# A change to a kernel

A Trainium2 kernel in raw Bass. Each change is traced through the code before it is run; then its result is given, and at the end why.

## The inputs

From the reference program:

~~~python
D_MODEL = 1024
BATCH = 1
SEQ = 256
DEPTH = 1
N_META = 16
ATTN_HEADS = 4
ATTN_HEAD_DIM = 64
ATTN_VALUE_DIM = 2 * ATTN_HEAD_DIM
ATTN_WIDTH = ATTN_HEADS * ATTN_VALUE_DIM
CONV_WIDTH = D_MODEL - ATTN_WIDTH
CONV_K = 3
MIX_WIDTH = ATTN_WIDTH + CONV_WIDTH
IN_PROJ_WIDTH = 3 * ATTN_WIDTH + 3 * CONV_WIDTH
N_EXPERTS = 16
EC_CAPACITY_FACTOR = 2
D_FF_EXPERT = 2 * D_MODEL
ROPE_THETA = 10000.0
Q_BLOCK = 128
NORM_EPS = 1e-6
N_BRANCHES = 4
BRANCH_WIDTH = 512
D_FF = 4 * D_MODEL
DN_HEADS = 4
DN_HEAD_DIM = 128
DN_CONV = 4
DN_CHUNK = 64
MLA_HEADS = 4
MLA_Q_RANK = 256
MLA_KV_RANK = 128
MLA_NOPE = 128
MLA_ROPE = 64
MLA_V = 128
MLA_QK_DIM = MLA_NOPE + MLA_ROPE
SG_GROUPS = 4
SG_GROUP_DIM = 128
SG_CHUNK = 128
FOX_HEADS = 4
FOX_HEAD_DIM = 128
D_IN = sum(IN_SPLITS)
_drawn_inputs = setup_inputs
def setup_inputs(seed=0):
    out = dict(first_inputs(seed))
    for name, value in second_inputs(seed + 1).items():
        if name != "x":
            out[name + "_2"] = value
    return out
def setup_inputs(seed=0):
    import zlib
    import numpy as np
    out = dict(_drawn_inputs(seed))
    spreads = {}
    factors = {'lambda_q1': 8.0,
     'attn_subln_g': 3.729,
     'ffn_norm_g': 3.964,
     'mla_q_norm_g_2': 6.351,
     'mla_kv_norm_g_2': 3.432,
     'mla_qk_q_g_2': 6.075,
     'mla_qk_k_g_2': 6.016,
     'fox_q_norm_g_2': 4.181,
     'fox_k_norm_g_2': 4.613,
     'dn_out_norm_g_2': 3.466,
     'sg_v_norm_g_2': 4.938,
     'sg_b_s_2': 3.411}
    for name, (base, spread) in spreads.items():
        noise = np.random.default_rng([zlib.crc32(name.encode()), seed]).standard_normal(out[name].shape)
        drawn = base * np.exp(spread * noise) if base else spread * noise
        out[name] = __import__('jax').numpy.asarray(drawn.astype(out[name].dtype))
    for name, factor in factors.items():
        out[name] = (out[name] * factor).astype(out[name].dtype)
    return out
~~~

## The kernel

This version passes the check below. Parts that the changes do not touch are left out, as marked.

~~~python
from contextlib import ExitStack
from itertools import cycle
import numpy as np
import concourse.bass as bass
from concourse import mybir
F32 = mybir.dt.float32
F32R = mybir.dt.float32r
I32 = mybir.dt.int32
ALU = mybir.AluOpType
ACT = mybir.ActivationFunctionType
AX = mybir.AxisListType.X
P = 128
D = 1024
L = 272
NM = 16
# ... lines 16 to 18 left out
TT = [(16, 128), (144, 128), (0, 16)]
# ... lines 20 to 32 left out
V_MIXG, V_CONV, V_SUB, V_LAM, V_WR = 0, 8, 20, 21, 277
# ... lines 34 to 79 left out
class Signals:
# ... lines 81 to 89 left out
    def mark(self, name, *event, by=1):
        self.count[name] = self.count.get(name, 0) + by
        if not self.final:
            assert event not in self.value, event
        self.value[event] = (name, self.count[name])
        return self.sem(name), by
    def at(self, *event):
        if not self.final:
            return None, 0
        name, n = self.value[event]
        return self.sem(name), n
    def now(self, name):
        return self.sem(name), self.count.get(name, 0)
# ... lines 103 to 105 left out
    def wait_ge(self, sem, value):
        if sem is not None and self.reached.get(sem.name, 0) < value:
            self.e.wait_ge(sem, value)
            self.reached[sem.name] = value
class Rehearsal:
    def then_inc(self, sem, by):
        return self
# ... lines 113 to 117 left out
    def wait_ge(self, sem, value):
        return self
# ... lines 120 to 125 left out
        before, self.held[bank] = self.held.get(bank), tile
        self.where[tile] = bank
        return before
    def of(self, *tile):
        return self.where.get(tile, 0)
def bc(ap, axis, n):
    a = ap.unsqueeze(axis)
    shape = list(a.shape)
    shape[axis] = n
    return a.broadcast_to(shape)
class Memory:
    def __init__(self, nc):
# ... lines 138 to 141 left out
        self.cst = cst = sb("cst", 0, NCST)
        self.vec = vec = sb("vec", 992, 416)
        self.gbc = sb("gbc", 1408, 1024)
        hx = 2432
        self.H = sb("H", hx, 3072).rearrange("p (t d) -> p t d", t=3)
# ... lines 147 to 152 left out
        self.ident = cst[:, C_ID:C_ID + 128]
# ... lines 154 to 166 left out
        self.ss, self.rs, self.mhalf = small(4), small(4), small(16)
# ... lines 168 to 173 left out
        self.fr = small(16)
# ... lines 175 to 186 left out
        at = [ring0]
# ... lines 188 to 195 left out
        at[0] = ring0 + 2048 * (WH_SLOT + 2)
# ... lines 197 to 208 left out
        at[0] = mix0
        self.qraw, self.t1, self.t2 = take("qraw", 2 * L, 2), take("t1", 2 * L, 2), take("t2", 2 * L, 2)
        at[0] = ar0
        self.XN = take("XN", 3072, 3)
        self.V = sb("V", ar0, 3 * 512).rearrange("p (a b) -> p a b", a=3)
        self.hnT = take("hnT", 8 * L, 8)
        junk0 = at[0]
        self.junk = take("junk", 1024)
        self.hnp = [sb("hnhi", at[0], 8 * L, F32R).rearrange("p (a b) -> p a b", a=8), hnlo]
# ... lines 218 to 223 left out
        at[0] = ar0
# ... lines 225 to 228 left out
        at[0] = ar0 + 6272
# ... lines 230 to 235 left out
        hi = sb("XNhi", xn0, 2048, F32R).rearrange("p (t c) -> p t c", t=2)
        lo = [sb("XNlo0", xn0 + 2048, 1024, F32R), sb("XNlo1", hx + 2048, 1024, F32R)]
        self.XNp = [[hi[:, ti, :] for ti in range(2)], lo]
        at[0] = ring0
# ... lines 240 to 250 left out
        at[0] = raw0 + 1024 * RAW
        KW = take("KW", NK2 + NW2)
        self.KW, self.KT, self.VW = KW, KW[:, 0:NK2], KW[:, NK2:NK2 + NW2]
        at[0] = ring0 + 2048 * WP_SLOT
# ... lines 255 to 316 left out
        at[0] = big0
# ... lines 318 to 324 left out
        at[0] = big0 + 16384 + 4 * 256
        self.rope_q, self.rope_k = take("ropeq", 256, 4, 2), take("ropek", 256, 4, 2)
        self.KR, self.kr_w = take("KR", 128, 2), take("krw", 128, 4)
        self.ZD, self.ZB = take("ZD", 256), take("ZB", 256)
# ... lines 329 to 335 left out
        w, hi, lo = (v.rearrange("p (k c) -> p k c", k=8) for v in (self.ring[i], self.wh[j % 5], self.ring_lo[i]))
# ... lines 337 to 340 left out
        at = (0, 2048, 2048, 0)[i] + m * 256
# ... lines 342 to 356 left out
def pe_program(pe, m, sig, banks):
    e, at, mark = pe.e, sig.at, sig.mark
    PS, ident = m.PS, m.ident
    def room(bank, *tile):
        before = banks.put(bank, *tile)
        if before is not None:
            pe.wait_ge(*at("out", *before))
        return bank
    def idle_run(n, bank, a, b):
# ... lines 366 to 372 stand in the diff
            b = room(2 * ti + half, "hnT1", ti, half)
            pe.wait_ge(*at("xn1", ti))
            for k in range(4):
                c = half * 4 + k
                ins = e.transpose(PS[:, b, k * 128:k * 128 + n], m.XN[0:n, ti, c * 128:c * 128 + 128], ident[0:n, 0:n])
            ins.then_inc(*mark("pe_turn", "in", "hnT1", ti, half))
    def first(j):
        pe.wait_ge(*at("first hi", j))
        pe.wait_ge(*at("first lo", j))
        return m.first_piece(j)[1:]
    def proj(tile, bank, j):
        b = room(bank, *tile)
        hi = m.first_piece(j)[1]
# ... lines 386 to 399 stand in the diff
        pe.wait_ge(*at("out", "kq", n))
        pe.wait_ge(*at("rotm"))
        e.matmul(PS[:, b, 0:L], m.rotm, m.qraw[:, n % 2, :], start=True, stop=True).then_inc(*mark("pe_proj", "in", "rot", n))
    def meta_values():
        c0, n = TT[2]
        b = room(6, "V", 2)
        for i in range(4, 6):
            pe.wait_ge(*at("w", i))
        for k in range(2):
            for g in range(4):
                o = (2 * (g % 2) + k) * 512
                ins = e.matmul(PS[32 * g:32 * g + n, b, :], m.hnT[:, 2 * g + k, c0:c0 + n],
                               m.ring[4 + g // 2][:, o:o + 512], start=(k == 0), stop=(k == 1), tile_position=(0, 32 * g))
        ins.then_inc(*mark("pe_proj", "in", "V", 2))
    def value_piece(p):
        hi, lo = first(8 + p)
        for ti, (c0, n) in enumerate(TT[:2]):
            b = room(6 + ti, "V", ti) if p == 0 else 6 + ti
            for k2 in range(2):
                k = 2 * p + k2
                for q, w in ((0, hi), (1, hi), (0, lo)):
                    ins = e.matmul(PS[:, b, :], m.hnp[q][:, k, c0:c0 + n], w[:, k2, :],
                                   start=(k == 0 and w is hi and q == 0), stop=(k == 7 and w is lo))
            if p == 3:
# ... lines 424 to 430 stand in the diff
    for n in range(8):
        proj(("kq", n), n % 4, n).then_inc(*mark("pe_proj", "in", "kq", n))
        if n == 4:
            meta_values()
        if n > 0:
            rotate(n - 1)
    def scores(u):
        ti, h = divmod(u, 4)
# ... lines 439 to 448 left out
        c0, n = TT[ti]
        for i in range(2):
# ... lines 451 to 455 left out
            e.matmul(PS[0:n, b, 0:L], m.qT[rows, h, c0:c0 + n], m.kT[rows, h, :], start=True, stop=True).then_inc(*mark("pe_attn", "in", "s", u, i))
    def turn_probs(u):
# ... lines 458 to 460 left out
        for kt, (k0, kn) in enumerate(TT):
            ins = e.transpose(PS[0:kn, b, kt * 128:kt * 128 + n], m.Am[0:n, u % 2, k0:k0 + kn], ident[0:n, 0:n])
        ins.then_inc(*mark("pe_attn", "in", "AT", u))
    def values(u):
        ti, h = divmod(u, 4)
        n = TT[ti][1]
# ... lines 467 to 470 left out
        if ti == 2:
            for kt, (k0, kn) in enumerate(TT):
# ... lines 473 to 477 left out
        for kt, (k0, kn) in enumerate(TT):
# ... lines 479 to 481 left out
    def turn_out(ti):
        c0, n = TT[ti]
        b = room(5 if ti < 2 else 4, "oT", ti)
        pe.wait_ge(*at("o normed", ti))
        if ti == 2:
            e.transpose(PS[:, b, 0:128], m.O[:, 2, 0:128], ident).then_inc(*mark("pe_attn", "in", "oT", 2))
            return
        for h in range(4):
            ins = e.transpose(PS[:, b, h * 128:h * 128 + n], m.O[0:n, ti, h * 128:h * 128 + 128], ident[0:n, 0:n])
        ins.then_inc(*mark("pe_attn", "in", "oT", ti))
# ... lines 492 to 499 left out
    for u in range(9):
# ... lines 501 to 506 left out
        if u == 7:
            turn_out(0)
# ... lines 509 to 513 left out
    def out_tile(ti, db, bank):
        c0, n = TT[ti]
        b = room(bank, "wo", ti, db)
        pe.wait_ge(*at("out", "oT", ti))
        for c in range(8):
# ... lines 519 to 523 left out
            ins = e.matmul(PS[0:n, b, :], m.mixT[:, c, c0:c0 + n], w[:, o:o + 512], start=(c == 0), stop=(c == 7))
        ins.then_inc(*mark("pe_out", "in", "wo", ti, db))
    def turn_rows(ti, b0, b1):
        c0, n = TT[ti]
        for half in range(2):
            b = room((b0, b1)[half], "hnT2", ti, half)
            pe.wait_ge(*(at("out", "wo", ti, half) if ti < 2 else at("meta rows")))
            for k in range(4):
                c = half * 4 + k
                ins = e.transpose(PS[:, b, k * 128:k * 128 + n], m.H[0:n, ti, c * 128:c * 128 + 128], ident[0:n, 0:n])
# ... lines 534 to 541 stand in the diff
    for c in range(4):
        for g in range(4):
            ch, db = 4 * (g % 2) + c, g // 2
            w = m.ring[ring_slot(12 + ch // 2)]
            o = (ch % 2) * 1024 + db * 512
            ins = e.matmul(PS[32 * g:32 * g + n, b, :], m.mixT[:, ch, c0:c0 + n], w[:, o:o + 512], start=(c == 0), stop=(c == 3),
# ... lines 548 to 554 left out
    def logits(ti, bank):
        c0, n = TT[ti]
        b = room(bank, "lg", ti)
        pe.wait_ge(*at("router gains"))
        for k in range(8):
            pe.wait_ge(*at("out", "hnT2", ti, k // 4))
            ins = e.matmul(PS[0:n, b, 0:16], m.hnT[:, k, c0:c0 + n], m.wr[:, k, :], start=(k == 0), stop=(k == 7))
# ... lines 562 to 566 left out
    for ti, (c0, n) in enumerate(TT):
        pe.wait_ge(*at("aff", ti))
        ins = e.transpose(PS[0:16, b, c0:c0 + n], m.af[0:n, ti, :], ident[0:n, 0:n])
    ins.then_inc(*mark("pe_out", "in", "affT"))
    b = room(7, "ranksT")
    idle_run(5, 0, ident, m.cst[:, 0:512])
    pe.wait_ge(*at("ranks"))
    for ti, (c0, n) in enumerate(TT[:2]):
        ins = e.transpose(PS[0:n, b, ti * 16:ti * 16 + 16], m.aT[0:16, c0:c0 + n], ident[0:16, 0:16])
    ins.then_inc(*mark("pe_out", "in", "ranksT"))
    misc = cycle((5, 6, 7))
    def gather(c):
        for half in range(2):
            b = room((4, 6)[c % 2] + half, "xg", c, half)
            for ti in range(2):
                pe.wait_ge(*at("xn hi", ti))
                pe.wait_ge(*at("xn lo", ti))
                pe.wait_ge(*at("slots", half, ti))
                for q in range(2):
                    ins = e.matmul(PS[:, b, 0:272], m.XNp[q][ti][:, c * 128:c * 128 + 128], m.S[:, ti, 8 * half:8 * half + 8, :],
                                   start=(ti == 0 and q == 0), stop=(ti == 1 and q == 1))
            ins.then_inc(*mark("pe_moe", "in", "xg", c, half))
# ... lines 589 to 607 left out
    def gates(p):
        b = room(next(misc), "gt", p)
        for ti in range(2):
            pe.wait_ge(*at("gated", p, ti))
            ins = e.transpose(PS[:, b, ti * 128:ti * 128 + 128], m.GA[:, ti, :], ident)
# ... lines 613 to 621 left out
    def turn_hidden(ex):
        for q in range(2):
            b = room(next(misc), "ht", ex, q)
            pe.wait_ge(*at("out", "gu", ex, q, 1))
            for i in range(4):
                ins = e.transpose(PS[:, b, i * 128:i * 128 + 128], m.SL[:, q, i * 128:i * 128 + 128], ident)
# ... lines 628 to 658 left out
    def tile3(b, K, lhs, rhs):
        for k in range(K):
            for q, (p1, p2) in enumerate(PASSES):
# ... lines 662 to 670 left out
    def tile_early(i, bank):
        v = [x.rearrange("p (k c) -> p k c", k=8) for x in piece(P_QKV + i)]
        b = room(bank, "qkv", i)
        for k in range(8):
            pe.wait_ge(*at("early hi", k))
            pe.wait_ge(*at("early lo", k))
            for q, (p1, p2) in enumerate(PASSES):
# ... lines 678 to 680 left out
        hi, lo = (x.rearrange("p (k c) -> p k c", k=8) for x in piece(n))
# ... lines 682 to 699 left out
    for i in range(EARLY):
        tile_early(i, 4 + i % 4).then_inc(*mark("pe_c_proj", "in", "qkv", i))
        if i == 2:
# ... lines 703 to 705 left out
            e.matmul(PS[:, b, 0:256], m.ones, m.ZD, start=True, stop=True).then_inc(*mark("pe_norm", "in", "scales"))
# ... lines 707 to 731 left out
    for ti in range(2):
# ... lines 733 to 756 left out
    for ti in range(2):
        for w, (src, name) in enumerate(((m.N[:, ti, 0:4], "qn"), (m.N[:, ti, 4:8], "kn"), (m.KB[:, ti], "kb"), (m.QD[:, ti], "qd"))):
# ... lines 759 to 762 left out
        for ti in range(2):
# ... lines 764 to 855 left out
    for ti in range(2):
# ... lines 857 to 859 left out
        ti, r0 = c // 2, 64 * (c % 2)
# ... lines 861 to 897 left out
        for ti in range(2):
# ... lines 899 to 908 left out
        for ti in range(2):
# ... lines 910 to 928 left out
        fox, h, ti = UNITS[u]
# ... lines 930 to 944 left out
    def turn_scores(u):
        ti = UNITS[u][2]
        b = room(next(rot), "pt", u)
        pe.wait_ge(*at("probs", u))
        for kt in range(ti + 1):
            ins = e.transpose(PS[:, b, kt * 128:kt * 128 + 128], m.SCs[u % 4][:, kt * 128:kt * 128 + 128], ident)
        ins.then_inc(*mark("pe_attn2", "in", "pt", u))
    def value(u):
        fox, h, ti = UNITS[u]
# ... lines 954 to 995 left out
    def quad(k, last, acts, w, name):
        for db in range(2):
            for ti in range(2):
                b = room(4 + 2 * ti + db, name, ti, db) if k == 0 else 4 + 2 * ti + db
                for q, (p1, p2) in enumerate(PASSES):
# ... lines 1001 to 1011 left out
    for j in range(4):
        b = room(j, "h2", j)
        for k2 in range(2):
            for ti in range(2):
                pe.wait_ge(*at("out", "h2o", ti, j // 2))
                c = 256 * j + 128 * k2
                ins = e.transpose(PS[:, b, 256 * k2 + 128 * ti:256 * k2 + 128 * ti + 128], m.H[:, ti, c:c + 128], ident)
        ins.then_inc(*mark("pe_norm", "in", "h2", j))
    for i in range(32):
        tile_sides(P_FF1 + i, "ff1", i).then_inc(*mark("pe_ff", "in", "ff1", i))
    for i in range(32):
        w = piece(P_FF2 + i)
        pe.wait_ge(*at("ff hi", i))
        pe.wait_ge(*at("ff lo", i))
        quad(i, 31, m.fh, w, "ff2").then_inc(*mark("pe_merge", "in", "ff2", 1, 1) if i == 31 else mark("pe_ff", "ff2 used", i))
# ... lines 1027 to 1036 stand in the diff
    for ti, (c0, n) in enumerate(TT):
        act.wait_ge(*at("x", ti))
        act.wait_ge(*now("act_norm"))
        e.activation(m.junk[0:n, :], H[0:n, ti, :], ACT.Square, accum_out=m.ss[0:n, ti:ti + 1]).then_inc(*mark("act_norm", "ss1", ti))
    def first_hi(j):
        w, hi, lo = m.first_piece(j)
# ... lines 1043 to 1047 left out
        e.copy(hi, w).then_inc(*mark("act_first", "first hi", j))
    def rows_hi(ti):
        c0, n = TT[ti]
        for half in range(2):
            k4 = slice(4 * half, 4 * half + 4)
            act.wait_ge(*at("out", "hnT1", ti, half))
            e.copy(m.hnp[0][:, k4, c0:c0 + n], m.hnT[:, k4, c0:c0 + n]).then_inc(*mark("act_norm", "hn hi", ti, half))
# ... lines 1055 to 1060 left out
    for n in range(8):
# ... lines 1062 to 1068 left out
        if n == 4:
            act.wait_ge(*at("in", "V", 2))
            e.copy(m.V[0:NM, 2, :], PS[96:96 + NM, banks.of("V", 2), :]).then_inc(*mark("act_proj", "V quarter"))
        if n == 3:
            act.wait_ge(*at("angle"))
            e.activation(m.sinN.rearrange("p t c -> p (t c)"), m.rr, ACT.Sin).then_inc(*mark("act_norm", "sin"))
            act.wait_ge(*at("angle cos"))
            e.activation(m.cosN.rearrange("p t c -> p (t c)"), m.kk, ACT.Sin).then_inc(*mark("act_norm", "cos"))
            act.wait_ge(*at("lambda sums"))
            e.activation(m.l3, m.l2, ACT.Exp).then_inc(*mark("act_norm", "lambda exps"))
    for j in range(12, 15):
        first_hi(j)
    def turned_probs(u):
# ... lines 1082 to 1086 left out
        src = PS[:, b, 0:256].rearrange("p (k c) -> p k c", k=2)[:, :, 0:n]
        e.copy(m.AT[:, u % 2, 0:2, 0:n], src).then_inc(*mark("act_attn", "AT half", u))
        e.copy(m.AT[0:NM, u % 2, 2, 0:n], PS[0:NM, b, 256:256 + n]).then_inc(*mark("act_attn", "out", "AT", u))
# ... lines 1090 to 1112 left out
    for ti in range(2):
# ... lines 1114 to 1128 left out
    def square(ti):
        n = TT[ti][1]
        act.wait_ge(*at("in", "conv", 11))
        act.wait_ge(*now("act_out"))
        e.activation(m.junk[0:n, :], H[0:n, ti, :], ACT.Square, accum_out=m.ss[0:n, ti:ti + 1]).then_inc(*mark("act_out", "ss2", ti))
# ... lines 1134 to 1137 left out
    def normed_turned(ti):
        c0, n = TT[ti]
        b = banks.of("hnT2", ti, 0)
        act.wait_ge(*at("in", "hnT2", ti, 0))
        src = PS[:, b, :].rearrange("p (k c) -> p k c", k=4)[:, :, 0:n]
        e.copy(m.hnT[:, 0:4, c0:c0 + n], src).then_inc(*mark("act_out", "out", "hnT2", ti, 0))
# ... lines 1144 to 1151 left out
    for g in range(1, 4):
        e.copy(m.O[0:NM, g - 1, :], PS[32 * g:32 * g + NM, b, :]).then_inc(*mark("act_out", "wo2 quarter", g))
    normed_turned(0)
    act.wait_ge(*at("meta rows"))
# ... lines 1156 to 1161 left out
    for ti in (0, 2, 1):
        c0, n = TT[ti]
# ... lines 1164 to 1171 left out
    e.dma_start(m.gbc, t["gbc"][1]).then_inc(*mark("ld_gbc", "gbc", 1, by=16))
# ... lines 1173 to 1207 left out
    def row_sums(src, c, *event):
        act.wait_ge(*now("act_sums"))
        e.activation(m.JKf, src, ACT.Square, accum_out=c).then_inc(*mark("act_sums", "sums", *event))
    for ti in range(2):
# ... lines 1212 to 1214 left out
    e.dma_start(m.SW, t["sgw"]).then_inc(*mark("ld_sgw", "sgw", by=16))
    for ti in range(2):
        act.wait_ge(*at("hg", ti))
# ... lines 1218 to 1244 left out
        for ti in range(2):
# ... lines 1246 to 1275 left out
    for ti in range(2):
        act.wait_ge(*at("in", "N", ti, 0))
        e.copy(m.N[:, ti, 0:4, :], PS[:, banks.of("N", ti, 0), :].rearrange("p (g c) -> p g c", g=4)).then_inc(*mark("act_gdn", "out", "N", ti, 0))
    for ti in range(2):
# ... lines 1280 to 1289 left out
    def sums(parts, c, *event):
        for g, v in enumerate(parts):
# ... lines 1292 to 1294 left out
            e.activation(m.JK[:, g % 4, 0:v.shape[1]], v, ACT.Square, accum_out=c[:, g:g + 1]).then_inc(*mark("act_sums", *said))
    for ti in range(2):
# ... lines 1297 to 1304 left out
    e.activation(m.JK[:, 0, 0:1], m.eg[:, 0:1], ACT.Gelu_apprx_tanh).then_inc(*mark("act_sums", "table"))
# ... lines 1306 to 1308 left out
    for ti in range(2):
# ... lines 1310 to 1313 left out
    for ti in range(2):
# ... lines 1315 to 1322 left out
    for ti in range(2):
# ... lines 1324 to 1411 left out
        for ti in range(2):
# ... lines 1413 to 1419 left out
        for ti in range(2):
# ... lines 1421 to 1442 left out
        fox, h, ti = UNITS[u]
# ... lines 1444 to 1479 left out
    for ti in range(2):
# ... lines 1481 to 1508 left out
    for k in range(8):
        act.wait_ge(*at("in", "h2", k // 2))
        act.wait_ge(*at("in", "h2o", 1, 1))
        e.mul(m.hT[0][:, k, :], PS[:, banks.of("h2", k // 2), 256 * (k % 2):256 * (k % 2) + 256],
              m.vec[:, V_N2 + k:V_N2 + k + 1]).then_inc(*mark("act_norm2", "h2 hi", k))
# ... lines 1514 to 1516 left out
    for i in range(32):
# ... lines 1518 to 1524 left out
        if i in (4, 6):
            ti = i // 2 - 2
            row_sums(H[:, ti, :], m.fr[:, 8 + ti:9 + ti], "h2", ti)
# ... lines 1528 to 1530 left out
    for db in range(2):
        for ti in range(2):
            act.wait_ge(*at("out", "ff2", ti, db))
            e.dma_start(t["out"][:, ti, db * 512:db * 512 + 512], H[:, ti, db * 512:db * 512 + 512]).then_inc(*mark("st_out", "stored", ti, db, by=16))
# ... lines 1535 to 1554 left out
    if n < P_FF2:
        return "in", "ff1", n - P_FF1
    return "ff2 used", n - P_FF2
def dve_program(dve, m, sig, banks, t):
    e, at, mark, now = dve.e, sig.at, sig.mark, sig.now
    PS, H = m.PS, m.H
# ... lines 1561 to 1590 stand in the diff
    e.tensor_copy(m.posf, m.posi).then_inc(*mark("dve_norm", "posf"))
    dve.wait_ge(*now("dve_norm"))
    e.tensor_tensor(ang.rearrange("p (t c) -> p t c", t=2), bc(m.posf, 2, 32), bc(m.invf, 1, 2), ALU.mult).then_inc(*mark("dve_norm", "ang"))
    dve.wait_ge(*now("dve_norm"))
    e.tensor_scalar(kk, ang, 1.0 / TWO_PI, 12582912.0, ALU.mult, ALU.add).then_inc(*mark("dve_norm", "turns raw"))
    dve.wait_ge(*now("dve_norm"))
    e.tensor_scalar(kk, kk, -12582912.0, None, ALU.add).then_inc(*mark("dve_norm", "turns"))
    for i, (c, src) in enumerate(((C1, ang), (C2, rr), (C3, rr))):
        dve.wait_ge(*now("dve_norm"))
        e.scalar_tensor_tensor(rr, kk, -c, src, ALU.mult, ALU.add).then_inc(*mark("dve_norm", "less turns", i))
    dve.wait_ge(*now("dve_norm"))
    e.tensor_scalar(rr, rr, 3.1415925, -3.1415925, ALU.min, ALU.max).then_inc(*mark("dve_norm", "angle"))
    dve.wait_ge(*now("dve_norm"))
    e.tensor_scalar(kk, rr, TWO_PI / 4, TWO_PI / 2, ALU.add, ALU.is_gt).then_inc(*mark("dve_norm", "over"))
    dve.wait_ge(*now("dve_norm"))
    e.scalar_tensor_tensor(kk, kk, -TWO_PI, rr, ALU.mult, ALU.add).then_inc(*mark("dve_norm", "wrapped"))
    dve.wait_ge(*now("dve_norm"))
    e.tensor_scalar(kk, kk, TWO_PI / 4, 3.1415925, ALU.add, ALU.min).then_inc(*mark("dve_norm", "quarter on"))
    dve.wait_ge(*now("dve_norm"))
    e.tensor_scalar(kk, kk, -3.1415925, None, ALU.max).then_inc(*mark("dve_norm", "angle cos"))
    dve.wait_ge(*at("vec"))
    e.tensor_tensor(m.wr, m.wr, bc(m.cst[:, C_FG:C_FG + 8], 2, 16), ALU.mult).then_inc(*mark("dve_norm", "router gains"))
    e.tensor_tensor(m.g1, m.cst[:, C_GF:C_GF + 8], m.cst[:, C_N1:C_N1 + 8], ALU.mult).then_inc(*mark("dve_norm", "gains"))
    vl = m.vec[:, V_LAM:V_LAM + 256].rearrange("p (i a d) -> p i a d", i=2, a=2)
    lt = m.lt.rearrange("p (i d) -> p i d", i=2)
    e.tensor_tensor(lt, vl[:, :, 0, :], vl[:, :, 1, :], ALU.mult).then_inc(*mark("dve_norm", "lambda products"))
    dve.wait_ge(*now("dve_norm"))
    e.tensor_reduce(m.l2, lt, AX, ALU.add).then_inc(*mark("dve_norm", "lambda sums"))
    def values_sum():
        dve.wait_ge(*at("V quarter"))
        dve.wait_ge(*at("in", "V", 2))
        for g in range(3):
            event = ("out", "V", 2) if g == 2 else ("V sum", g)
            dve.wait_ge(*now("dve_attn"))
            e.tensor_tensor(m.V[0:NM, 2, :], m.V[0:NM, 2, :], PS[32 * g:32 * g + NM, banks.of("V", 2), :], ALU.add).then_inc(*mark("dve_attn", *event))
# ... lines 1626 to 1639 left out
    for n in range(8):
# ... lines 1641 to 1643 left out
        first_lo(n + 4)
    first_lo(12)
# ... lines 1646 to 1649 left out
    first_lo(13)
    def softmax(u):
# ... lines 1652 to 1657 left out
        if u == 0:
            first_lo(14)
        elif u < 8:
            first_lo(16 + u)
# ... lines 1662 to 1669 left out
        e.tensor_scalar(m.Am[0:n, j, :], m.Pm[0:n, j, 1, :], rowl[:, 1:2], None, ALU.mult).then_inc(*mark("dve_attn", "A half", u))
        dve.wait_ge(*now("dve_attn"))
        e.scalar_tensor_tensor(m.Am[0:n, j, :], m.Pm[0:n, j, 0, :], rowr[:, 0:1], m.Am[0:n, j, :], ALU.mult, ALU.add).then_inc(*mark("dve_attn", "A", u))
    def conv(i):
        mo, part = divmod(i, 3)
        j = mo % 2
        def cw(k):
            return m.vec[:, V_CONV + 3 * mo + k:V_CONV + 3 * mo + k + 1]
        src = PS[:, banks.of("conv", i), 0:L]
# ... lines 1679 to 1704 left out
    def out_normed(ti):
        dve.wait_ge(*at("o power", ti))
# ... lines 1707 to 1712 left out
        e.tensor_tensor(o3, o3, bc(sr, 2, 128), ALU.mult).then_inc(*mark("dve_attn", "o normed", ti))
    def out_turned(ti):
        c0, n = TT[ti]
        dve.wait_ge(*at("in", "oT", ti))
        src = PS[:, banks.of("oT", ti), 0:512 if ti < 2 else 128].rearrange("p (h c) -> p h c", h=4)[:, :, 0:n]
        e.tensor_scalar(m.mixT[:, 0:4, c0:c0 + n], src,
                        m.vec[:, V_SUB:V_SUB + 1], 0.8, ALU.mult, ALU.mult).then_inc(*mark("dve_attn", "out", "oT", ti))
    for u in range(9):
        softmax(u)
        if u == 0:
            first_lo(15)
            first_lo(16)
# ... lines 1725 to 1729 left out
        elif u == 7:
            out_turned(0)
# ... lines 1732 to 1736 left out
    out_turned(1)
    out_sums(2)
    out_normed(2)
    def mean(ti):
        n = TT[ti][1]
        dve.wait_ge(*at("ss2", ti))
        e.tensor_scalar(m.rs[0:n, ti:ti + 1], m.ss[0:n, ti:ti + 1], 1.0 / D, EPS, ALU.mult, ALU.add).then_inc(*mark("dve_out", "ms2", ti))
    def normed(ti):
        n = TT[ti][1]
# ... lines 1746 to 1748 left out
        e.scalar_tensor_tensor(m.XN[0:n, ti, :], H[0:n, ti, :], rs, m.gbc[0:n, :], ALU.mult, ALU.mult).then_inc(*mark("dve_out", "xn2", ti))
# ... lines 1750 to 1752 left out
    def normed_turned(ti):
        c0, n = TT[ti]
        dve.wait_ge(*at("in", "hnT2", ti, 1))
        src = PS[:, banks.of("hnT2", ti, 1), :].rearrange("p (k c) -> p k c", k=4)[:, :, 0:n]
        e.tensor_copy(m.hnT[:, 4:8, c0:c0 + n], src).then_inc(*mark("dve_out", "out", "hnT2", ti, 1))
    def residual(ti, db):
# ... lines 1759 to 1767 stand in the diff
    b = banks.of("wo2")
    dve.wait_ge(*at("in", "wo2"))
    h0, h1 = H[0:NM, 2, 0:512], H[0:NM, 2, 512:1024]
    dve.wait_ge(*at("wo2 quarter", 3))
    e.tensor_tensor(h0, h0, PS[0:NM, b, :], ALU.add).then_inc(*mark("dve_out", "out", "wo2"))
    e.tensor_tensor(h1, h1, m.O[0:NM, 1, :], ALU.add).then_inc(*mark("dve_out", "meta part"))
    dve.wait_ge(*now("dve_out"))
    e.tensor_tensor(h0, h0, m.O[0:NM, 0, :], ALU.add).then_inc(*mark("dve_out", "meta half"))
    e.tensor_tensor(h1, h1, m.O[0:NM, 2, :], ALU.add).then_inc(*mark("dve_out", "meta rows"))
    normed_turned(0)
    mean(2)
# ... lines 1779 to 1781 left out
    mean(1)
    normed_turned(1)
    normed(1)
    for ti in (0, 2, 1):
        n = TT[ti][1]
# ... lines 1787 to 1792 left out
    for ti in (0, 2, 1):
        n = TT[ti][1]
# ... lines 1795 to 1822 left out
    for half in range(2):
        e0, e1 = 8 * half, 8 * half + 8
        for ti in range(2):
            e.tensor_tensor(m.S[:, ti, e0:e1, :], bc(m.iota[:, 0:CAP], 1, 8), bc(m.ps[:, ti, e0:e1], 2, CAP), ALU.is_equal).then_inc(*mark("dve_route", "slots", half, ti))
# ... lines 1827 to 1833 left out
    def scattered(p):
        for db in range(2):
            for ti in range(2):
                hv = H[:, ti, db * 512:db * 512 + 512]
# ... lines 1838 to 1843 left out
    for ex in range(NE):
# ... lines 1845 to 1849 left out
        if ex % 2 == 0:
            if ex >= 2:
                scattered(p - 1)
            for ti in range(2):
                if p > 0:
                    dve.wait_ge(*at("in", "gt", p - 1))
                e.tensor_tensor(m.GA[:, ti, :].rearrange("p (e s) -> p e s", e=2)[:, :, 0:CAP], m.S[:, ti, 2 * p:2 * p + 2, :].bitcast(F32),
                                bc(m.af[:, ti, 2 * p:2 * p + 2], 2, CAP), ALU.mult).then_inc(*mark("dve_moe", "gated", p, ti))
# ... lines 1858 to 1870 left out
        src, g = turned(k)
# ... lines 1872 to 1875 left out
    for ti in range(2):
        e.tensor_tensor(m.XB[:, ti, :], H[:, ti, :], m.gbc, ALU.mult).then_inc(*mark("dve_norm2", "hg", ti))
    for ti in range(2):
        x = m.fr[:, ti:ti + 1]
        dve.wait_ge(*at("sums", "h", ti))
        e.tensor_scalar(x, x, 1.0 / D, EPS, ALU.mult, ALU.add).then_inc(*mark("dve_norm2", "mean h", ti))
# ... lines 1882 to 1895 stand in the diff
    lo(4)
    dve.wait_ge(*at("in", "scales"))
    e.tensor_copy(m.ZB, PS[:, banks.of("scales"), 0:256]).then_inc(*mark("dve_norm2", "out", "scales"))
    dve.wait_ge(*now("dve_norm2"))
    for k in range(8):
        src, g = turned(k)
        event = ("out", "h1", k // 2) if k % 2 else ("h1 half", k)
# ... lines 1903 to 1924 left out
    def mean_of(c, mean, *event):
        dve.wait_ge(*at("sums", *event))
        e.tensor_scalar(c, c, mean, EPS, ALU.mult, ALU.add).then_inc(*mark("dve_side", "mean", *event))
    spx, spa, beta = m.spx, m.spa, m.beta
    for ti in range(2):
        dve.wait_ge(*at("out", "nat", 0, ti))
    e.tensor_tensor(spx[:, :, 0:4], m.MS[:, :, 448:452], bc(m.VW[:, W_DT:W_DT + 4], 1, 2), ALU.add).then_inc(*mark("dve_gdn", "sp dt"))
    e.tensor_tensor(spx[:, :, 4:8], m.MS[:, :, 456:460], bc(m.VW[:, W_FB:W_FB + 4], 1, 2), ALU.add).then_inc(*mark("dve_gdn", "sp fb"))
# ... lines 1933 to 1942 left out
    e.scalar_tensor_tensor(m.g8, spa[:, :, 0:4], -1.0, bc(m.ea, 1, 2), ALU.mult, ALU.mult).then_inc(*mark("dve_gdn", "g8"))
# ... lines 1944 to 1949 left out
    e.tensor_tensor(m.RB, bc(tric, 1, 8), bc(g8f, 2, 128), ALU.mult).then_inc(*mark("dve_gdn", "RB"))
# ... lines 1951 to 1955 left out
    for ti in range(2):
# ... lines 1957 to 1972 left out
    def scaled(dst, src, c, W, *event):
        e.tensor_tensor(dst, src, bc(c, 2, W), ALU.mult).then_inc(*mark("dve_gdn", *event))
    for ti in range(2):
# ... lines 1976 to 1978 left out
        dve.wait_ge(*at("power", "n8", ti))
        e.tensor_scalar(c[:, 0:4], c[:, 0:4], 128.0 ** -0.5, None, ALU.mult).then_inc(*mark("dve_gdn", "q power", ti))
# ... lines 1981 to 1991 left out
    e.tensor_tensor(m.DT, m.DT, bc(tric, 1, 8), ALU.mult).then_inc(*mark("dve_gdn", "DT"))
    for ti in range(2):
# ... lines 1994 to 1999 left out
        for ti in range(2):
# ... lines 2001 to 2004 left out
    def latent_norm(ti):
        parts = (("cq", 0, 256, 1.0 / 256), ("ckv", 256, 384, 1.0 / 128), ("kr", 384, 448, None))
        for name, a, z, mean in parts[:2]:
            v = m.MS[:, ti, a:z]
            dve.wait_ge(*at("power", name, ti))
# ... lines 2010 to 2020 left out
    def sg_norm(ti):
        c = m.c4["sg", ti]
        mean_of(c, 1.0 / 128, "sg", ti)
        dve.wait_ge(*at("power", "sg", ti))
# ... lines 2025 to 2036 left out
    def fox_norm(ti, q):
# ... lines 2038 to 2041 left out
        dve.wait_ge(*at("power", name, ti))
        e.tensor_tensor(v4, v4, bc(c, 2, 128), ALU.mult).then_inc(*mark("dve_side", "fox normed", ti, q))
# ... lines 2044 to 2092 left out
    for q in range(2):
        dve.wait_ge(*at("in", "X0", q))
        e.tensor_tensor(m.X[:, 4 * q:4 * q + 4, :], bc(m.ident, 1, 4), PS[:, banks.of("X0", q), :].rearrange("p (r c) -> p r c", r=4), ALU.subtract).then_inc(*mark("dve_gdn", "out", "X0", q))
    dve.wait_ge(*at("level", 0))
    e.tensor_tensor(m.XT, bc(m.ident, 1, 8), m.M[0], ALU.subtract).then_inc(*mark("dve_gdn", "XT 0"))
    dve.wait_ge(*at("sgw"))
    e.tensor_tensor(m.SW, m.SW, bc(tri, 1, 4), ALU.mult).then_inc(*mark("dve_gdn", "SW"))
# ... lines 2100 to 2122 left out
    for c in range(4):
        ti, r0 = c // 2, 64 * (c % 2)
# ... lines 2125 to 2136 left out
        if c < 3:
# ... lines 2138 to 2140 left out
            e.tensor_tensor(m.SD, m.STs[c % 2], bc(m.egl[:, o:o + 4], 2, 128), ALU.mult).then_inc(*mark("dve_gdn", "faded", c))
# ... lines 2142 to 2147 left out
    def row_start(h):
# ... lines 2149 to 2153 left out
        e.tensor_scalar(m.R0, m.KT[:, K_TRI:K_TRI + 256], m.lf[:, 0, h:h + 1], None, ALU.mult).then_inc(*mark("dve_attn2", "rows half", h))
# ... lines 2155 to 2157 left out
        for ti in range(2):
# ... lines 2159 to 2162 left out
    def on_norm(ti):
        v, c = m.ON[:, ti], m.c4["on", ti]
        mean_of(c, 1.0 / 128, "on", ti)
        dve.wait_ge(*at("power", "on", ti))
# ... lines 2167 to 2184 left out
        fox, h, ti = UNITS[u]
# ... lines 2186 to 2203 left out
    def query_norm(ti):
        dve.wait_ge(*at("power", "q", ti))
        e.tensor_scalar(m.c4["q", ti], m.c4["q", ti], 192.0 ** -0.5, None, ALU.mult).then_inc(*mark("dve_side", "q scale", ti))
    def key_power(ti):
# ... lines 2208 to 2211 left out
        e.tensor_scalar(c, c, 1.0 / 192, EPS, ALU.mult, ALU.add).then_inc(*mark("dve_side", "mean", "k", ti))
    def key_norm(ti):
        c = m.c4["k", ti]
        dve.wait_ge(*at("power", "k", ti))
        e.tensor_tensor(m.MK[:, ti], m.MK[:, ti], bc(c, 2, 128), ALU.mult).then_inc(*mark("dve_side", "k scaled", ti))
        dve.wait_ge(*at("k rotated", ti))
        e.tensor_tensor(m.MR[:, ti], bc(m.KR[:, ti, :], 1, 4), bc(c, 2, 64), ALU.mult).then_inc(*mark("dve_side", "kr scaled", ti))
    for u in range(16):
# ... lines 2220 to 2236 left out
        elif u in (9, 12):
            ti = u // 3 - 3
            e.scalar_tensor_tensor(H[:, ti, :], H[:, ti, :], m.fr[:, ti:ti + 1], m.gbc, ALU.mult, ALU.mult).then_inc(*mark("dve_norm2", "residual", ti))
# ... lines 2240 to 2245 left out
        hi, lo_ = (m.BH[:, q, i % 2, :] if i > 0 else m.B0[:, q, :] for q in range(2))
# ... lines 2247 to 2279 left out
    for db in range(2):
        for ti in range(2):
            hv = H[:, ti, db * 512:db * 512 + 512]
# ... lines 2283 to 2285 left out
    for k in range(8):
# ... lines 2287 to 2289 left out
        e.scalar_tensor_tensor(m.hT[1][:, k, :], PS[:, banks.of("h2", j), 256 * (k % 2):256 * (k % 2) + 256], m.vec[:, V_N2 + k:V_N2 + k + 1],
# ... lines 2291 to 2295 left out
    for i in range(32):
# ... lines 2297 to 2304 left out
        if i in (8, 10):
            r = m.fr[:, 4 + i // 2:5 + i // 2]
            dve.wait_ge(*at("sums", "h2", i // 2 - 4))
            e.tensor_scalar(r, r, 1.0 / D, EPS, ALU.mult, ALU.add).then_inc(*mark("dve_norm2", "mean h2", i // 2 - 4))
# ... lines 2309 to 2313 left out
    for db in range(2):
        for ti in range(2):
            hv = H[:, ti, db * 512:db * 512 + 512]
            dve.wait_ge(*at("in", "ff2", ti, db))
            dve.wait_ge(*at("h2 scale", ti))
            e.scalar_tensor_tensor(hv, PS[:, banks.of("ff2", ti, db), :], m.fr[:, 8 + ti:9 + ti], hv, ALU.mult, ALU.add).then_inc(*mark("dve_ff", "out", "ff2", ti, db))
def pool_program(pool, m, sig, banks, t):
    e, at, mark, now = pool.e, sig.at, sig.mark, sig.now
    mhalf, KT, VW = m.mhalf, m.KT, m.VW
    pool.wait_ge(*at("mhalf"))
    for ti, (c0, n) in enumerate(TT):
# ... lines 2325 to 2327 left out
        e.tensor_tensor(rs, rs, mhalf[0:n, 0:1], ALU.pow).then_inc(*mark("pool_first", "rs1", ti))
# ... lines 2329 to 2337 left out
    for ti, (c0, n) in enumerate(TT):
# ... lines 2339 to 2347 left out
        e.tensor_tensor(sr, sr, mhalf[:, 0:H_], ALU.pow).then_inc(*mark("pool_first", "o power", ti))
    for ti in (0, 2, 1):
        c0, n = TT[ti]
# ... lines 2351 to 2353 left out
        e.tensor_tensor(rs, rs, mhalf[0:n, 0:1], ALU.pow).then_inc(*mark("pool_first", "rs2", ti))
    pool.wait_ge(*at("max8", 0))
    pool.wait_ge(*at("xn hi", 1))
    e.tensor_tensor(m.XNp[1][1], m.XN[:, 1, :], m.XNp[0][1].bitcast(F32), ALU.subtract).then_inc(*mark("pool_first", "xn lo", 1))
    pool.wait_ge(*now("pool_first"))
    for n in range(3):
        pool.wait_ge(*at("hi", n))
        e.tensor_tensor(m.wp_lo[n], m.raw[n], m.wp_hi[n].bitcast(F32), ALU.subtract).then_inc(*mark("pool_norm", "lo", n))
# ... lines 2362 to 2372 stand in the diff
        cb = m.cb[:, i, 3:259]
        e.tensor_tensor(cb, cb, m.ZB, ALU.mult).then_inc(*mark("pool_conv", "conv2 scaled", i))
    pool.wait_ge(*now("pool_norm"))
    def power(c, G, *event):
        pool.wait_ge(*at("mean", *event))
        pool.wait_ge(*now("pool_side"))
        e.tensor_tensor(c, c, mhalf[:, 0:G], ALU.pow).then_inc(*mark("pool_side", "power", *event))
    pool.wait_ge(*at("cos"))
    pool.wait_ge(*at("kw2"))
    for name, table, o in (("q", m.rope_q, W_QG + 128), ("k", m.rope_k, W_KG + 128)):
        g1, g2 = (bc(VW[:, o + 32 * i:o + 32 * i + 32], 1, 2) for i in range(2))
        for i, (a, g) in enumerate(((m.cosN, g1), (m.sinN, g2), (m.cosN, g2), (m.sinN, g1))):
            e.tensor_tensor(table[:, i], a, g, ALU.mult).then_inc(*mark("pool_side", "table", name, i))
    for ti in range(2):
        power(m.n8[ti], 8, "n8", ti)
    def turned(out, x, table, w, *event):
        x1, x2 = x[..., 0:32], x[..., 32:64]
        for i, (a, t_) in enumerate(zip((x1, x2, x2, x1), table)):
# ... lines 2391 to 2393 left out
        e.tensor_tensor(out[..., 0:32], w[0], w[1], ALU.subtract).then_inc(*mark("pool_side", "turned first", *event))
        e.tensor_tensor(out[..., 32:64], w[2], w[3], ALU.add).then_inc(*mark("pool_side", *event))
    for ti in range(2):
        pool.wait_ge(*at("out", "nat", 0, ti))
        turned(m.KR[:, ti, :], m.MS[:, ti, 384:448], [m.rope_k[:, i, ti, :] for i in range(4)], [m.kr_w[:, i, :] for i in range(4)], "k rotated", ti)
    def level_mask(n):
        pool.wait_ge(*now("pool_side"))
        mask = KT[:, K_LEV + 128 * n:K_LEV + 128 * n + 128]
        e.tensor_tensor(m.M[n % 2], m.LT, bc(mask, 1, 8), ALU.mult).then_inc(*mark("pool_side", "level", n))
    for ti in range(2):
# ... lines 2404 to 2406 left out
    for n in range(1, 6):
# ... lines 2408 to 2414 left out
        if n == 1:
            for ti in range(2):
                power(m.c1["cq", ti], 1, "cq", ti)
                power(m.c1["ckv", ti], 1, "ckv", ti)
        elif n == 2:
            for ti in range(2):
                power(m.c4["sg", ti], 4, "sg", ti)
        elif n == 3:
            power(m.c4["fq", 0], 4, "fq", 0)
        elif n == 4:
            power(m.c4["fq", 1], 4, "fq", 1)
        else:
            power(m.c4["fk", 0], 4, "fk", 0)
    power(m.c4["fk", 1], 4, "fk", 1)
    for ti in range(2):
        power(m.c4["on", ti], 4, "on", ti)
    def queries_turned(ti):
# ... lines 2432 to 2434 left out
        turned(x, x, [bc(m.rope_q[:, i, ti, :], 1, 4) for i in range(4)], m.rope_w, "q rotated", ti)
    for ti in range(2):
        power(m.c4["q", ti], 4, "q", ti)
        queries_turned(ti)
        power(m.c4["k", ti], 4, "k", ti)
    n = 0
    for i in range(1, 4):
        for mo in range(8):
            pool.wait_ge(*at("out", "br", i, mo))
            pool.wait_ge(*now("pool_merge"))
            e.tensor_tensor(m.MT[:, mo, :], m.MT[:, mo, :], m.TM[:, n % 2, :], ALU.add).then_inc(*mark("pool_merge", "MT", i, mo))
# ... lines 2446 to 2451 stand in the diff
        if i < 4:
            return "in", "kq", 2 * i + 1
        if i < 6:
            return ("V part", 1) if i == 4 else ("in", "V", 1)
        if i < 12:
# ... lines 2457 to 2460 left out
    def freed(i):
# ... lines 2462 to 2476 left out
        return [("in", "wo", 1, 1), ("meta rows",)]
    def fetch(i, src):
# ... lines 2479 to 2482 left out
        elif i == 1:
            sp.wait_ge(*at("ident"))
            sp.wait_ge(*at("vec"))
# ... lines 2486 to 2489 left out
        e.dma_start(m.ring[s], src).then_inc(*mark(f"ring{s}", "w", i, by=16))
    def fetch_four(i, src):
        for j in range(4):
            if brought(i + j) == i + j:
# ... lines 2494 to 2498 left out
                e.dma_start(m.ring_four[s // 4][:, o:o + 2048 * n], src[:, o:o + 2048 * n]).then_inc(*mark(f"ring{s}", "w", i + j, by=16))
# ... lines 2500 to 2509 left out
    def fetch_raw(r, src, freed):
# ... lines 2511 to 2514 left out
        e.dma_start(m.raw[r % RAW][:, 0:src.shape[1]], src).then_inc(*mark(f"raw{r % RAW}", "raw", r, by=16))
        done[r] = freed
    for n in range(P_END):
# ... lines 2518 to 2523 left out
        if n == 2:
            sp.wait_ge(*at("used", last_of(RAW_SLOT + 1)))
            sp.wait_ge(*at("used", last_of(RAW_SLOT + 2)))
            e.dma_start(m.KW, t["kw2"]).then_inc(*mark("ld_kw2", "kw2", by=16))
# ... lines 2528 to 2531 left out
        m.PS = ctx.enter_context(nc.psum_tensor("PS", [P, 8, 512], F32))
        sig = Signals(lambda name: ctx.enter_context(nc.semaphore(name)))
        banks = Banks()
# ... lines 2535 to 2573 left out
def layout(i):
    a = {}
    a["x"] = np.ascontiguousarray(i["x"][0].reshape(2, 128, D).transpose(1, 0, 2))
    a["meta"] = np.ascontiguousarray(i["meta_tokens"])
    a["cst"] = constants()
    a["cst"][:, C_GF:C_GF + 8] = col(i["final_norm_g"])
    a["cst"][:, C_N1:C_N1 + 8] = col(i["norm1_g_2"][0])
    a["cst"][:, C_FG:C_FG + 8] = col(i["ffn_norm_g"][0])
# ... lines 2582 to 2589 left out
    v = np.zeros((P, NVEC), np.float32)
    v[:, V_MIXG:V_MIXG + 8] = col(i["mix_norm_g"][0])
# ... lines 2592 to 2596 left out
    for j, n in enumerate(("lambda_q1", "lambda_k1", "lambda_q2", "lambda_k2")):
# ... lines 2598 to 2649 left out
~~~

## The check

Each version is built for the chip and then run in the instruction-level simulator with its race detector on. The run must end, and the outputs must be finite and agree with the reference within bounds. A version can fail by a data race, a semaphore race, a deadlock, NaN or inf, wrong values, a read of memory that it has not written, or a refusal by the build. The simulator fills memory that was never written with NaN and refuses most reads of bytes that still belong to an earlier tile.

## Change 1, to the kernel above

~~~diff
--- before.py
+++ after.py
@@ -366,7 +366,7 @@
         for _ in range(n):
             e.matmul(PS[:, bank, 0:b.shape[1]], a, b, start=True, stop=True)
     pe.wait_ge(*at("zeros"))
-    idle_run(13, 7, m.ZD[:, 0:128], m.ZD)
+    idle_run(9, 7, m.ZD[:, 0:128], m.ZD)
     pe.wait_ge(*at("ident"))
     for ti, (c0, n) in enumerate(TT):
         for half in range(2):
@@ -386,14 +386,14 @@
         pe.wait_ge(*at("first hi", j))
         for k in range(8):
             e.matmul(PS[:, b, 0:L], hi[:, k, :], m.hnp[0][:, k, :], start=(k == 0), stop=False)
-        hi, lo = first(j)
-        for k in range(8):
-            e.matmul(PS[:, b, 0:L], lo[:, k, :], m.hnp[0][:, k, :], start=False, stop=False)
         for ti in range(3):
             for half in range(2):
                 pe.wait_ge(*at("hn lo", ti, half))
         for k in range(8):
-            ins = e.matmul(PS[:, b, 0:L], hi[:, k, :], m.hnp[1][:, k, :], start=False, stop=(k == 7))
+            e.matmul(PS[:, b, 0:L], hi[:, k, :], m.hnp[1][:, k, :], start=False, stop=False)
+        hi, lo = first(j)
+        for k in range(8):
+            ins = e.matmul(PS[:, b, 0:L], lo[:, k, :], m.hnp[0][:, k, :], start=False, stop=(k == 7))
         return ins
     def rotate(n):
         b = room(4 + n % 2, "rot", n)
@@ -424,7 +424,7 @@
                 ins.then_inc(*mark("pe_proj", "in", "V", ti))
         if p < 3:
             ins.then_inc(*mark("pe_proj", "V part", p))
-    idle_run(4, 7, ident, m.cst[:, 0:256])
+    idle_run(3, 7, ident, m.cst[:, 0:256])
     for ti in range(3):
         for half in range(2):
             pe.wait_ge(*at("hn hi", ti, half))
@@ -534,8 +534,8 @@
             ins.then_inc(*mark("pe_out", "in", "hnT2", ti, half))
     out_tile(0, 0, 0)
     turn_out(1)
+    turn_out(2)
     out_tile(0, 1, 1)
-    turn_out(2)
     c0, n = TT[2]
     b = room(5, "wo2")
     pe.wait_ge(*at("out", "oT", 2))
@@ -1027,10 +1027,10 @@
 def act_program(act, m, sig, banks, t):
     e, at, mark, now = act.e, sig.at, sig.mark, sig.now
     PS, H = m.PS, m.H
-    e.dma_start(H[:, 0, :], t["x"][:, 0, :]).then_inc(*mark("ld_x0", "x", 0, by=16))
-    e.dma_start(H[:, 1, :], t["x"][:, 1, :]).then_inc(*mark("ld_x1", "x", 1, by=16))
+    e.dma_start(H[0:NM, 2, :], t["meta"]).then_inc(*mark("ld_x2", "x", 2, by=16))
     e.dma_start(m.cst[:, 0:256], t["cst"][:, 0:256]).then_inc(*mark("ld_ident", "ident", by=16))
-    e.dma_start(H[0:NM, 2, :], t["meta"]).then_inc(*mark("ld_x2", "x", 2, by=16))
+    act.wait_ge(*at("zeros"))
+    e.activation(m.junk[:, 0:8], m.ZD[:, 0:8], ACT.Square).then_inc(*mark("act_norm", "table"))
     e.dma_start(m.vec[:, 0:NVEC], t["vec"]).then_inc(*mark("ld_vec", "vec", by=16))
     e.dma_start(m.cst[:, 256:], t["cst"][:, 256:]).then_inc(*mark("ld_cst", "rotm", by=16))
     e.dma_start(m.gbc, t["gbc"][0]).then_inc(*mark("ld_gbc", "gbc", 0, by=16))
@@ -1561,30 +1561,34 @@
     mhalf, kk, rr, ang = m.mhalf, m.kk, m.rr, m.ang
     e.memset(m.ZD, 0.0).then_inc(*mark("dve_zeros", "zeros"))
     e.memset(mhalf, -0.5).then_inc(*mark("dve_norm", "mhalf"))
+    def rows_turned(ti):
+        c0, n = TT[ti]
+        dve.wait_ge(*at("vec"))
+        for half in range(2):
+            dve.wait_ge(*at("in", "hnT1", ti, half))
+            src = PS[:, banks.of("hnT1", ti, half), :].rearrange("p (k c) -> p k c", k=4)[:, :, 0:n]
+            g = bc(m.vec[:, V_MIXG + half * 4:V_MIXG + half * 4 + 4], 2, n)
+            e.tensor_tensor(m.hnT[:, half * 4:half * 4 + 4, c0:c0 + n], src, g, ALU.mult).then_inc(*mark("dve_norm", "out", "hnT1", ti, half))
     for ti, (c0, n) in enumerate(TT):
         rs = m.rs[0:n, ti:ti + 1]
         dve.wait_ge(*at("ss1", ti))
         e.tensor_scalar(rs, m.ss[0:n, ti:ti + 1], 1.0 / D, EPS, ALU.mult, ALU.add).then_inc(*mark("dve_norm", "ms1", ti))
         dve.wait_ge(*at("rs1", ti))
         e.tensor_scalar(m.XN[0:n, ti, :], H[0:n, ti, :], rs, None, ALU.mult).then_inc(*mark("dve_norm", "xn1", ti))
-    dve.wait_ge(*at("vec"))
-    for ti, (c0, n) in enumerate(TT):
-        for half in range(2):
-            dve.wait_ge(*at("in", "hnT1", ti, half))
-            src = PS[:, banks.of("hnT1", ti, half), :].rearrange("p (k c) -> p k c", k=4)[:, :, 0:n]
-            g = bc(m.vec[:, V_MIXG + half * 4:V_MIXG + half * 4 + 4], 2, n)
-            e.tensor_tensor(m.hnT[:, half * 4:half * 4 + 4, c0:c0 + n], src, g, ALU.mult).then_inc(*mark("dve_norm", "out", "hnT1", ti, half))
+        if ti == 1:
+            rows_turned(0)
+    rows_turned(1)
+    rows_turned(2)
     def first_lo(j):
         w, hi, lo = m.first_piece(j)
         dve.wait_ge(*at("first hi", j))
         e.tensor_tensor(lo, w, hi.bitcast(F32), ALU.subtract).then_inc(*mark("dve_first", "first lo", j))
-    first_lo(0)
     for ti, (c0, n) in enumerate(TT):
         for half in range(2):
             hn, hi, lo = (v[:, half * 4:half * 4 + 4, c0:c0 + n] for v in (m.hnT, *m.hnp))
             dve.wait_ge(*at("hn hi", ti, half))
             e.tensor_tensor(lo, hn, hi.bitcast(F32), ALU.subtract).then_inc(*mark("dve_norm", "hn lo", ti, half))
-    for j in range(1, 4):
+    for j in range(4):
         first_lo(j)
     dve.wait_ge(*at("invf"))
     dve.wait_ge(*at("rotm"))
@@ -1759,9 +1763,9 @@
         hv = H[:, ti, db * 512:db * 512 + 512]
         dve.wait_ge(*at("in", "wo", ti, db))
         e.tensor_tensor(hv, hv, PS[:, banks.of("wo", ti, db), :], ALU.add).then_inc(*mark("dve_out", "out", "wo", ti, db))
+    out_turned(2)
     residual(0, 0)
     residual(0, 1)
-    out_turned(2)
     mean(0)
     normed(0)
     normed_lo(0)
@@ -1882,14 +1886,14 @@
     lo(3)
     for ti in range(2):
         x, y, z = m.fr[:, ti:ti + 1], m.fr[:, 2 + ti:3 + ti], m.fr[:, 4 + ti:5 + ti]
-        dve.wait_ge(*at("power h", ti))
+        dve.wait_ge(*at("powers h"))
         dve.wait_ge(*at("sums", "hg", ti))
         e.scalar_tensor_tensor(z, y, 1.0 / D, x, ALU.mult, ALU.mult).then_inc(*mark("dve_norm2", "mean hg", ti))
         dve.wait_ge(*now("dve_norm2"))
         e.tensor_scalar(z, z, x, EPS, ALU.mult, ALU.add).then_inc(*mark("dve_norm2", "mean hg eps", ti))
     for ti in range(2):
         x, z = m.fr[:, ti:ti + 1], m.fr[:, 4 + ti:5 + ti]
-        dve.wait_ge(*at("power hg", ti))
+        dve.wait_ge(*at("powers hg"))
         e.tensor_scalar(z, z, x, None, ALU.mult).then_inc(*mark("dve_norm2", "h1 scale", ti))
         dve.wait_ge(*now("dve_norm2"))
         e.tensor_scalar(m.ZD[:, 128 * ti:128 * ti + 128], m.ident, z, None, ALU.mult).then_inc(*mark("dve_norm2", "diagonal", ti))
@@ -2362,11 +2366,11 @@
     pool.wait_ge(*at("in", "sc", 7, 1, 1))
     e.memset(m.cb[:, :, 0:3], 0.0).then_inc(*mark("pool_norm", "cb zero"))
     for name, o in (("h", 0), ("hg", 4)):
+        x = m.fr[:, o:o + 2]
         for ti in range(2):
-            x = m.fr[:, o + ti:o + ti + 1]
-            pool.wait_ge(*at("mean " + name if o == 0 else "mean hg eps", ti))
-            pool.wait_ge(*now("pool_norm"))
-            e.tensor_tensor(x, x, mhalf[:, 0:1], ALU.pow).then_inc(*mark("pool_norm", "power " + name, ti))
+            pool.wait_ge(*at("mean h" if o == 0 else "mean hg eps", ti))
+        pool.wait_ge(*now("pool_norm"))
+        e.tensor_tensor(x, x, mhalf[:, 0:2], ALU.pow).then_inc(*mark("pool_norm", "powers " + name))
     pool.wait_ge(*at("out", "scales"))
     for i in range(EARLY):
         pool.wait_ge(*at("out", "qkv", i))
@@ -2446,6 +2450,8 @@
             n += 1
 def sp_program(sp, m, sig, banks, t):
     e, at, mark = sp.e, sig.at, sig.mark
+    e.dma_start(m.H[:, 0, :], t["x"][:, 0, :]).then_inc(*mark("ld_x0", "x", 0, by=16))
+    e.dma_start(m.H[:, 1, :], t["x"][:, 1, :]).then_inc(*mark("ld_x1", "x", 1, by=16))
     e.dma_start(m.posi, t["pos"]).then_inc(*mark("ld_pos", "positions", by=16))
     e.dma_start(m.invf, t["kw2"][:, K_INV:K_INV + 32]).then_inc(*mark("ld_pos", "invf", by=16))
     def used(i):
~~~

### Trace

1. Hunks in order.
 - PE warm-up run drops from 13 to 9 matmuls, bank 7, reading ZD.
 - `proj`: the `hi x hnp[1]` pass now precedes the `lo x hnp[0]` pass; banks n%4 for `kq`; stop moves to the last lo matmul.
 - The second idle run drops from 4 to 3, bank 7.
 - `turn_out(2)` (bank 4) moves before `out_tile(0, 1, 1)`.
 - ACT: the x loads leave its queue, meta moves first, and a Square from `m.ZD[:, 0:8]` into `m.junk[:, 0:8]` is added, marked on `act_norm`.
 - DVE: `rows_turned(0)` runs inside the norm loop at ti == 1; 1 and 2 run after the loop; `first_lo(0)` moves after the `hn lo` subtractions.
 - DVE: `out_turned(2)` moves before the residuals.
 - DVE and Pool: per-tile `power h` and `power hg` become `powers h` and `powers hg`, on fr[:, 0:2] and fr[:, 4:6].
 - SP: issues the two x loads on `ld_x0` and `ld_x1`.

2. Warm-up runs. The first follows `pe.wait_ge(*at("zeros"))`, so ZD is written. The second reads ident and cst[:, 0:256], which arrive in the one `ident` load. Fewer trips remove no wait. Both close.

3. `proj`. For j = 0 the group opens with start at k = 0 of hi x hnp[0] on bank 0, then adds eight matmuls for hnp[1] and eight for lo. Exactly one start and one stop per region remain. Could lo be read early? `hi, lo = first(j)` waits `first hi` and `first lo` before those eight. Could hnp[1] be read early? The six `hn lo` waits stand directly before it. The sum is the same three products, with only rounding order changed.

4. Does moving `first_lo(0)` make a cycle? DVE now does six `hn lo` pieces, each waiting for `hn hi`, then first_lo(0..3). PE needs `hn lo` and then `first lo 0`, the same order. `hn hi` needs `out hnT1`, issued earlier on DVE. ACT reusing a `wh` slot first arises at j = 5 (j % 5), which needs projection 0 only. No cycle in the printed lines.

5. Start-up. ACT waits `zeros`, DVE's first instruction, then issues vec. DVE in `rows_turned(0)` waits vec and `in hnT1 0`. PE's transposes of tile 0 need only zeros, ident and `xn1 0`. SP issues x before anything else; its later wait for ident and vec is met by ACT's loads. Every producer precedes its consumer, so no deadlock. ACT reads H after `at("x", ti)` on the moved semaphores, and each of the two has one load of 16.

6. The new Square writes junk[:, 0:8]. The loop's first Square writes the same bytes on ACT, but `act.wait_ge(*now("act_norm"))` waits for count 1 first. ZD is next overwritten by ACT's own `hn hi` copies, which come behind that wait on ACT. Closed by these two.

7. Early `rows_turned(0)`. The memory is what needs care: `self.junk = take("junk", 1024)` starts at junk0, and `hnp[0]` is `sb("hnhi", at[0], 8 * L, F32R)`. at[0] would be past junk unless it is reset in between; the printed code saves `junk0 = at[0]` before taking junk, and `take` advances at[0]. The hnhi line uses at[0] immediately after junk is taken. Question: do they overlap?

8. With `take` advancing, as its successive uses for qraw, t1 and t2 show, hnhi begins 1024 words past junk0 and occupies 2176 words. junk occupies [junk0, junk0 + 1024). The two are disjoint, so `hn hi 0` on ACT need not wait for `ss1 2`. The previous transitive order through ms1 2 is lost but protects no shared bytes between these names. The question closes on the allocation line.

9. What else did the old order give tile 0? `out hnT1 0` used to follow `xn1 2`. `rows_turned(0)` writes hnT[:, :, 16:144]; hnT follows XN (3072 words from ar0), so it shares nothing with XN tile 2, which DVE writes afterwards. `hn hi 0` now may run before `xn1 2`. It writes beyond junk, also outside XN. ACT's ss1 2 reads H tile 2, which none of these write. The hnlo address lies in omitted lines, but `hn lo` still follows every xn1 on DVE and every transpose of XN: rows_turned(2) waits for PE's last transpose before any `hn lo`. Its ordering is therefore not weakened with respect to XN.

10. PSUM for the early evacuation. Tile 0 uses banks 0 and 1; PE writes tiles 1 and 2 in banks 2 to 5. DVE reads bank 0 after `in hnT1 0 0`, and the projection on bank 0 waits through `room` for `out hnT1 0 0`. Different banks, so no collision.

11. `turn_out(2)`. On PE the order is turn_out(1) on bank 5, turn_out(2) on bank 4, out_tile(0,1) on bank 1. `o normed 2` comes from DVE after out_turned(1), which needs `in oT 1`, already issued. `room(4)` waits for the former holder's evacuation; that line is unseen. DVE's out_turned(2) then needs only `in oT 2`. It writes mixT[:, 0:4, 0:16] while out_tile(0,1) reads columns 16:144: disjoint. The `wo2` group still waits `out oT 2`, and bank 5 is released by `out oT 1`. Residual 0,0 merely waits later.

12. Powers. `mean h` 0 and 1 are both issued before DVE waits for `powers h`. Both `mean hg eps` come in one loop, before any `powers hg` wait. Pool takes [128, 2] from fr and mhalf[:, 0:2]; mhalf has 16 columns, all -0.5, and is in SBUF, as GpSimd requires. Columns 0:2 and 4:6 are disjoint. `now("pool_norm")` still precedes each. The two DVE readers printed use the new names; another reader under an old name would be in omitted lines.

13. Weighing. No deadlock, wrong operand or unwritten read appears. The riskiest access is `hn hi 0`, now free of `ss1 2`; the consecutive junk and hnhi allocation keeps it apart, provided at[0] advances as `take` does elsewhere. Were hnhi to share junk's bytes, that write would be an unordered pair on ACT, which is the main residual risk. The forecast is a pass.

Verdict before the run: it passes the check (chance of passing: 66 in 100).

### Result

The version was refused by the build.

~~~text
AssertionError: ('table',)
  line 2652, in kernel: program(nc, t)
  line 2542, in program: act_program(Lane(Rehearsal()), m, sig, banks, t)
  line 1305, in act_program: e.activation(m.JK[:, 0, 0:1], m.eg[:, 0:1], ACT.Gelu_apprx_tanh).then_inc(*mark("act_sums", "table"))
  line 93, in mark: assert event not in self.value, event
~~~

## Trying a fix

The message names the event `('table',)`, refused by `assert event not in self.value, event` in `mark` during the rehearsal of `act_program`. The change's new Square at the head of that program marks `"table"` on `act_norm`. Much later the existing Gelu activation into `m.JK[:, 0, 0:1]` marks `"table"` on `act_sums`. The key in `self.value` is the event alone, without the semaphore's name, so the second mark collides. The Gelu line is where the message stops, but the line added by the change set it off. Pool's `"table", name, i` events are longer tuples and do not collide. A repair has to give the new Square an event of its own. Renaming it there leaves the older line and any unprinted user of its event intact.

~~~diff
--- before.py
+++ after.py
@@ -1031,5 +1031,5 @@
     e.dma_start(m.cst[:, 0:256], t["cst"][:, 0:256]).then_inc(*mark("ld_ident", "ident", by=16))
     act.wait_ge(*at("zeros"))
-    e.activation(m.junk[:, 0:8], m.ZD[:, 0:8], ACT.Square).then_inc(*mark("act_norm", "table"))
+    e.activation(m.junk[:, 0:8], m.ZD[:, 0:8], ACT.Square).then_inc(*mark("act_norm", "first square table"))
     e.dma_start(m.vec[:, 0:NVEC], t["vec"]).then_inc(*mark("ld_vec", "vec", by=16))
     e.dma_start(m.cst[:, 256:], t["cst"][:, 256:]).then_inc(*mark("ld_cst", "rotm", by=16))
~~~

The key `("first square table",)` matches no printed event, so the Gelu's `"table"` is again the first of its name. The semaphore, its count and the wait through `now("act_norm")` stay as they were, so the rename adds no ordering risk. What remains is a fault that the refusal hid: a left-out reader of the old power events, or an unordered access after the early `rows_turned(0)`. The printed waits and allocations make a pass likelier. Chance of passing: 80 in 100.

The patched version passed the check.

The run confirms that the clashing event name was the only fault the check finds in this version; the patched version was not run on a chip. The patch cures the fault for the check: the new Square has an event of its own, and nothing of the change is given up. Renaming the Gelu line's mark would also separate the two names, if no left-out line waits for it. "What remains is a fault that the refusal hid" named only a possibility; the run found none. No hunk was tested alone.

## Why change 1 failed

`Signals.mark` keys its dictionary by the event tuple alone; the semaphore's name is only part of the stored value, `self.value[event] = (name, self.count[name])`. While `final` is false, a tuple may therefore be marked once, whichever engine or semaphore marks it. Before the change the Gelu line was the sole holder of its tuple. The rule comes from the kernel's own code.

On a chip. The build refuses this version, so no program exists and nothing reaches a chip.

The trace in hindsight. Step 6 fell short. It checked the added Square's bytes in junk and ZD and the wait on `act_norm`, and never tested the name of the new event against the other marks. A mark on another semaphore is not thereby another event, and a search of the printed code for the name finds the second use.

Step 12 did consider new names, but only whether readers of `powers hg` and `powers h` used them, not whether a new name was already taken. Step 13 then found no deadlock, wrong operand or unwritten read, placed the main risk in junk and hnhi, and forecast a pass, which was wrong. The patched version keeps that layout and passed the simulator's check.

Step 5 says SP issues x "before anything else", which holds for SP's queue only.

To carry over. When a change adds a `mark` in a kernel with this kind of registry, compare its whole event tuple, without the semaphore name, with every other event marked by any engine's program, since `mark` asserts that it is unique.
